# A change to a kernel

A Trainium2 kernel in raw Bass. Each change is traced through the code before it is run; then its result is given, and at the end why.

## The inputs

From the reference program:

~~~python
D_MODEL = 1024
BATCH = 1
SEQ = 256
DEPTH = 2
DEC_BATCH = 8
DEC_SEQ = 4
PAST_LEN = 2048
PAGE_SIZE = 128
MIX_WIDTH = D_MODEL
CONV_WIDTH = MIX_WIDTH // 2
CONV_K = 3
DN_HEADS = 4
DN_HEAD_DIM = (MIX_WIDTH - CONV_WIDTH) // DN_HEADS
DN_WIDTH = DN_HEADS * DN_HEAD_DIM
DN_CONV_K = 4
DN_CHUNK = 64
D_FF = 2816
N_EXPERTS = 8
TOP_K = 2
D_EXPERT = D_FF // 2
N_DENSE = (DEPTH + 1) // 2
N_MOE = DEPTH // 2
DEEPNORM_ALPHA = (2.0 * DEPTH) ** 0.25
DEEPNORM_BETA = (8.0 * DEPTH) ** -0.25
LN_EPS = 1e-5
RMS_EPS = 1e-6
OFF_CB = 0
OFF_CC = OFF_CB + CONV_WIDTH
OFF_CH = OFF_CC + CONV_WIDTH
OFF_QKV = OFF_CH + CONV_WIDTH
OFF_Z = OFF_QKV + 3 * DN_WIDTH
OFF_BETA = OFF_Z + DN_WIDTH
OFF_A = OFF_BETA + DN_HEADS
P_TOTAL = OFF_A + DN_HEADS
kernel_name = 'hymba_conv_gdn_deepnorm_adaln_step'
F32 = jnp.float32
_drawn_inputs = setup_inputs
def setup_inputs(seed: int = 0) -> dict:
    key = jax.random.key(seed)
    ks = jax.random.split(key, 32)
    nrm = jax.random.normal
    d = D_MODEL
    dt = jnp.exp(jax.random.uniform(ks[10], (DEPTH, DN_HEADS), F32, np.log(1e-3), np.log(1e-1)))
    return {
        'x_prompt': nrm(ks[0], (BATCH, SEQ, d), F32),
        'x_sample': nrm(ks[1], (DEC_BATCH, DEC_SEQ, d), F32),
        'state_conv': nrm(ks[2], (DEPTH, DEC_BATCH, CONV_K - 1, CONV_WIDTH), F32),
        'state_dn_conv': nrm(ks[3], (DEPTH, DEC_BATCH, DN_CONV_K - 1, 3 * DN_WIDTH), F32),
        'state_dn': 0.1 * nrm(ks[4], (DEPTH, DEC_BATCH, DN_HEADS, DN_HEAD_DIM, DN_HEAD_DIM), F32),
        'c_prompt': nrm(ks[5], (BATCH, d), F32),
        'c_sample': nrm(ks[6], (DEC_BATCH, d), F32),
        'w_in': nrm(ks[7], (DEPTH, d, P_TOTAL), F32) * d ** -0.5,
        'conv_w': nrm(ks[8], (DEPTH, CONV_K, CONV_WIDTH), F32) * CONV_K ** -0.5,
        'dn_conv_w': nrm(ks[9], (DEPTH, DN_CONV_K, 3 * DN_WIDTH), F32) * DN_CONV_K ** -0.5,
        'a_log': jnp.log(jax.random.uniform(ks[11], (DEPTH, DN_HEADS), F32, 1.0, 16.0)),
        'dt_bias': dt + jnp.log(-jnp.expm1(-dt)),
        'dn_norm_w': 1.0 + 0.02 * nrm(ks[12], (DEPTH, DN_HEAD_DIM), F32),
        'w_out': nrm(ks[13], (DEPTH, MIX_WIDTH, d), F32) * MIX_WIDTH ** -0.5 * DEEPNORM_BETA,
        'w_ada': nrm(ks[14], (DEPTH, d, 6 * d), F32) * d ** -0.5 * 0.2,
        'b_ada': 0.02 * nrm(ks[15], (DEPTH, 6 * d), F32),
        'ln_g': 1.0 + 0.02 * nrm(ks[16], (DEPTH, 2, d), F32),
        'ln_b': 0.02 * nrm(ks[17], (DEPTH, 2, d), F32),
        'w_ff_gate': nrm(ks[18], (N_DENSE, d, D_FF), F32) * d ** -0.5,
        'w_ff_up': nrm(ks[19], (N_DENSE, d, D_FF), F32) * d ** -0.5,
        'w_ff_down': nrm(ks[20], (N_DENSE, D_FF, d), F32) * D_FF ** -0.5 * DEEPNORM_BETA,
        'w_router': nrm(ks[21], (N_MOE, d, N_EXPERTS), F32) * d ** -0.5,
        'b_router': 0.01 * nrm(ks[22], (N_MOE, N_EXPERTS), F32),
        'w_exp_gate': nrm(ks[23], (N_MOE, N_EXPERTS, d, D_EXPERT), F32) * d ** -0.5,
        'w_exp_up': nrm(ks[24], (N_MOE, N_EXPERTS, d, D_EXPERT), F32) * d ** -0.5,
        'w_exp_down': nrm(ks[25], (N_MOE, N_EXPERTS, D_EXPERT, d), F32) * D_EXPERT ** -0.5 * DEEPNORM_BETA,
    }
def setup_inputs(seed=0):
    import zlib
    import numpy as np
    out = dict(_drawn_inputs(seed))
    spreads = {}
    factors = {'dn_norm_w': 7.359, 'b_router': 4.078}
    for name, (base, spread) in spreads.items():
        noise = np.random.default_rng([zlib.crc32(name.encode()), seed]).standard_normal(out[name].shape)
        drawn = base * np.exp(spread * noise) if base else spread * noise
        out[name] = jnp.asarray(drawn.astype(out[name].dtype))
    for name, factor in factors.items():
        out[name] = (out[name] * factor).astype(out[name].dtype)
    return out
~~~

## The kernel

This version passes the check below. Parts that the changes do not touch are left out, as marked.

~~~python
from contextlib import ExitStack
import concourse.bass as bass
from concourse import mybir
F32 = mybir.dt.float32
F32R = mybir.dt.float32r
ALU = mybir.AluOpType
ACT = mybir.ActivationFunctionType
AX_X = mybir.AxisListType.X
P = 128
D = 1024
KT = D // P
NP_ = 256
# ... lines 13 to 15 left out
N = NP_ + NS
# ... lines 17 to 30 left out
DX = FF // 2
XT = DX // P
# ... lines 33 to 44 left out
ADA_CB = 6 * D // 512
# ... lines 46 to 48 left out
XUP = 2 * XCB
XD_K = [6, XT - 6]
XDB = D // 256
# ... lines 52 to 54 left out
TT = 96
NTT = N // TT
# ... lines 57 to 73 left out
NSLOT = sum(w_ for _, _, w_ in SLOTS)
TILES = {r: [i for i, t in enumerate(SLOTS) if t[0] == r] for r in range(DENSE, NE)}
WMAX = max(CAPS[DENSE:])
UG_CUT = (0, 336, NSLOT)
# ... lines 78 to 120 left out
def steps_of():
# ... lines 122 to 139 left out
    for l in range(DEPTH):
# ... lines 141 to 239 left out
        one('c0')
        filler()
        one('c1')
# ... lines 243 to 283 left out
def banks_of(step):
# ... lines 285 to 322 left out
    if k == 'c0':
        return one(7, 2, 3)
    if k == 'c1':
# ... lines 326 to 387 left out
def program(nc, ins, outs, steps=None):
    steps = STEPS if steps is None else steps
    with ExitStack() as ctx:
# ... lines 391 to 393 left out
        def S(name):
            if name not in sems:
                sems[name] = ctx.enter_context(nc.semaphore(name))
            return sems[name]
        bank = [ctx.enter_context(nc.psum_tensor(f"bank{i}", [P, 512], F32)) for i in range(8)]
# ... lines 399 to 507 left out
        XIN = at("XIN", 0, [P, 3, D])
        PIN = at("PIN", 3 * D, [P, 3, P])
        CIN = at("CIN", 3 * D + 3 * P, [1 + NSEQ, D])
        CSI = at("CSI", 3 * D + 3 * P + D, [1 + NSEQ, D])
        ROW = at("ROW", 3 * D + 3 * P + 2 * D, [1, 16])
        PBR = at("PBR", 3 * D + 3 * P + 2 * D + 16, [P, 2, 2, H])
        PTM = at("PTM", 3 * D + 3 * P + 2 * D + 32, [P, 4, H])
        XSQ = at("XSQ", TT_O, [P, KT, N])
        LNM = at("LNM", TT_O + KT * N, [P, N])
        LNR = at("LNR", TT_O + KT * N + N, [P, N])
        WTM = at("WTM", TT_O + KT * N + 2 * N, [P, 2, NS])
        UAB = at("UAB", TT_O + KT * N + 2 * N + 2 * NS, [P, 2, KT, 1 + NSEQ])
        XAB = at("XAB", TT_O + KT * N + 2 * N + 2 * NS + 2 * KT * (1 + NSEQ), [P, 2, KT])
        HH = at("HH", 0, [P, FT, N], F32R)
        HL = at("HL", FT * N, [P, FT, N], F32R)
        SG = at("SG", 2 * FT * N, [P, 2, N])
        HF = at("HF", 2 * FT * N + 2 * N, [P, 2, N])
        WR = at("WR", QD_O, [P, KT, NE])
        BR = at("BR", QD_O + KT * NE, [1, NE])
        WTM2 = at("WTM2", 2 * FT * N + 4 * N, [P, 2, NS])
        def at_m(name, off, shape, dt=F32):
            n = 1
            for x in shape[1:]:
                n *= x
            assert mask_at + 4 * (off + n) <= limit, (name, mask_at + 4 * (off + n) - limit)
            return nc.alloc_sbuf_tensor_at(name, shape, dt, offset=mask_at + 4 * off)
        raw_x = [raw[:, i, :] for i in range(RAW)]
        lo_x = []
        for i in range(RAW):
            lo_x.append(nc.alloc_sbuf_tensor_at(f"lo_raw{i}", [P, BLK], F32R, offset=raw_at + 4 * BLK * i))
        for i in range(SPLIT):
            raw_x.append(nc.alloc_sbuf_tensor_at(f"raw_lo{i}", [P, BLK], F32, offset=lo_at + 4 * BLK * i))
            lo_x.append(lo[i])
# ... lines 541 to 548 stand in the diff
        YSL = at_m("YSL", 4096, [P, 2, D], F32R)
        XSG = at_m("XSG", o, [P, 2, N]); o += 2 * N
        XHF = at_m("XHF", o, [P, 2, N]); o += 2 * N
        GB = at_m("GB", o, [P, N]); o += N
        hi_x = list(hi)
        for i in (2, 3):
            hi_x.append(at_m(f"hi{i}", o, [P, BLK], F32R)); o += BLK
        ST = at_m("ST", o, [P, len(SLOTS), N], F32R); o += len(SLOTS) * N
        UG = at_m("UG", o, [P, KT, NSLOT]); o += KT * NSLOT
        OH = at_m("OH", o, [TT, NTT, NSLOT], F32R)
        DG = at_m("DG", o + (NTT * NSLOT + 7) // 8 * 8, [TT, DENSE, NTT, TT])
        UGH = at_m("UGH", o, [P, KT, WMAX], F32R)
        UGL = at_m("UGL", o + KT * WMAX, [P, KT, WMAX], F32R); o += 2 * KT * WMAX
        YTM2 = at_m("YTM2", o, [P, 2, NS]); o += 2 * NS
        HHX = nc.alloc_sbuf_tensor_at("HHX", [P, XT, WMAX], F32R, offset=uh_at)
        HLX = nc.alloc_sbuf_tensor_at("HLX", [P, XT, WMAX], F32R, offset=ul_at)
        HRX = nc.alloc_sbuf_tensor_at("HRX", [P, XT, WMAX], F32, offset=uh_at)
        LG = at_m("LG", o, [NE, N]); o += N
        IOTA = at_m("IOTA", o, [TT, WMAX]); o += WMAX
        IDX = at_m("IDX", o, [P, NE]); o += NE
        PR = at_m("PR", o, [TT, NTT, NE]); o += NTT * NE
        EQ = at_m("EQ", o, [TT, NTT, NE]); o += NTT * NE
        SEL = at_m("SEL", o, [TT, NTT, NE]); o += NTT * NE
        SE2 = at_m("SE2", o, [TT, NTT, NE]); o += NTT * NE
        POSM = at_m("POSM", o, [TT, NTT, NE]); o += NTT * NE
        POSR = at_m("POSR", o, [TT, NTT, NE]); o += NTT * NE
        GATR = at_m("GATR", o, [TT, NTT, NE]); o += NTT * NE
        PP = at_m("PP", o, [TT, NTT, NE, NE]); o += NTT * NE * NE
        RNK = at_m("RNK", o, [TT, NE, NE]); o += NE * NE
        RNX = at_m("RNX", o, [TT, NE, NE]); o += NE * NE
        KEY = at_m("KEY", o, [TT, NE]); o += NE
        NLE = at_m("NLE", o, [TT, NE]); o += NE
        RED = at_m("RED", o, [TT, 8]); o += 8
        EID = at_m("EID", o, [TT, NE], mybir.dt.int32); o += NE
        GSL = at_m("GSL", o, [P, len(SLOTS)]); o += len(SLOTS)
        YO = at("YO", 0, [P, 3, D])
# ... lines 585 to 587 left out
        def turned(r, ci):
# ... lines 589 to 591 left out
            for f in range(0, CHUNK[ci], 2):
                n_f = min(2, CHUNK[ci] - f)
                out.append((slice(4 * ci + f, 4 * ci + f + n_f), slice(0, w_),
                            bank[b0 + f // 2][:, 0:n_f * w_].rearrange("p (f w) -> p f w", f=n_f)))
            return out
        def x_lo(dve, g):
            dve.wait_ge(S("x_hi_made"), g + 1)
            if g in REST:
                dve.wait_ge(S("rest_mm"), REST.index(g) + 1)
            dve.tensor_tensor(lo_x[g % XRAW][:, 0:XG[g][2] * XG[g][3]], x_raw(g),
                              hi_x[g % XSPLIT][:, 0:XG[g][2] * XG[g][3]].bitcast(F32),
                              ALU.subtract).then_inc(S("x_lo_made"), 1)
# ... lines 604 to 616 left out
        def _(sp):
# ... lines 618 to 630 left out
            def step(s, i, base):
# ... lines 632 to 700 left out
                elif k == 'moe':
                    wg, wu, wd = ins['w_exp_gate'], ins['w_exp_up'], ins['w_exp_down']
                    for g, (r, b, kk, w_) in enumerate(XG):
# ... lines 704 to 716 left out
                        elif r < DENSE:
                            k0, c0 = XD_K[0] * P * (b % 2), (b - XUP) // 2 * 256
                            src = wd[0, bass.ds(eid, 1), k0:k0 + kk * P, c0:c0 + w_]
# ... lines 720 to 783 left out
        def _(pe):
# ... lines 785 to 816 left out
            def rest_block(g):
# ... lines 818 to 825 left out
                if b < SUP:
                    ci, up, half = b // 4, b // 2 % 2, b % 2
                    x_, to = UG[:, 4 * half:4 * half + 4, SLOTS[i][1]:SLOTS[i][1] + n_], 2 * up + 1
# ... lines 829 to 847 left out
                for k in range(kk):
                    for q, (c0, c1) in enumerate(columns(i, w_)):
                        mm = pe.matmul(bank[to][n_ * q:n_ * q + n_, 0:c1 - c0], x_[:, k, :], w[:, k, c0:c1],
# ... lines 851 to 859 left out
            def step(s, i, base):
# ... lines 861 to 994 left out
                elif k == 'att' or k == 'kk':
# ... lines 996 to 999 left out
                    for q, b in enumerate((6, 7, 2) if k == 'att' else (3, 6, 7)):
                        fill(base, b)
                        for x, u in enumerate([4 * q + y for y in range(4)] if q < 2 else [8]):
# ... lines 1003 to 1005 left out
                            else:
                                cols = slice((u % 2) * P, (u % 2) * P + P)
# ... lines 1008 to 1050 left out
                elif k == 'c0':
# ... lines 1052 to 1071 left out
                elif k == 'c1':
# ... lines 1073 to 1192 left out
                elif k == 'moe':
# ... lines 1194 to 1202 left out
                            pe.wait_ge(S("u_made"), QTR * (2 * l + 1) + d // 2 + 1)
                        mm = pe.matmul(bank[6][0:NE, 0:N], WR[:, d, :], U32[:, d, :], start=(d == 0), stop=(d == KT - 1))
                    mm.then_inc(S("logits_made"), 1)
                    for c in range(NTT):
                        for half in range(2):
                            for j in range(4):
                                mm = pe.transpose(bank[2 * c + half][0:TT, j * P:j * P + P],
                                                  U32[:, 4 * half + j, c * TT:c * TT + TT], ident[:, :])
                            mm.then_inc(S("ut_full"), 1)
                    pe.wait_ge(S("logits_copied"), 1)
                    pe.wait_ge(S("iota_made"), 1)
                    for c in range(NTT):
                        pe.matmul(bank[7][0:TT, NE * c:NE * c + NE], LG[:, c * TT:c * TT + TT], ident[0:NE, 0:NE],
                                  start=True, stop=False)
                        mm = pe.matmul(bank[7][0:TT, NE * c:NE * c + NE], ones[0:1, 0:TT], BR[0:1, :], start=False, stop=True)
                    mm.then_inc(S("logits_turned"), 1)
                    pe.wait_ge(S("sel_made"), 1)
                    for c in range(NTT):
                        mm = pe.matmul(bank[6][0:TT, 4 * NE:5 * NE], ones[0:TT, 0:TT], SEL[:, c, :],
                                       start=(c == 0), stop=(c == NTT - 1))
                    mm.then_inc(S("counted"), 1)
                    for c in range(NTT):
                        for c2 in range(c):
                            pe.matmul(bank[7][0:TT, NE * c:NE * c + NE], ones[0:TT, 0:TT], SEL[:, c2, :],
                                      start=(c2 == 0), stop=False)
                        mm = pe.matmul(bank[7][0:TT, NE * c:NE * c + NE], tri[0:TT, 0:TT], SEL[:, c, :],
                                       start=(c == 0), stop=True)
                    mm.then_inc(S("placed"), 1)
# ... lines 1231 to 1249 stand in the diff
                            pe.wait_ge(S("st_read"), i - 1)
                        for c in range(NTT):
                            for q in range(SPREAD[i]):
                                if SPREAD[i] == 1:
                                    pe.transpose(bank[6 + i % 2][0:w_, c * TT:c * TT + TT],
                                                 OH[:, c, off:off + w_].bitcast(F32), ident[0:TT, 0:TT])
                                else:
                                    pe.matmul(bank[6 + i % 2][w_ * q:w_ * q + w_, c * TT:c * TT + TT],
                                              OH[:, c, off:off + w_].bitcast(F32), ident[0:TT, 0:TT], start=True, stop=True)
                        for c in range(NTT):
                            for q in range(SPREAD[i]):
                                mm = pe.matmul(bank[6 + i % 2][w_ * q:w_ * q + w_, N:N + 1], OH[:, c, off:off + w_].bitcast(F32),
                                               GATR[:, c, r:r + 1], start=(c == 0), stop=(c == NTT - 1))
                        mm.then_inc(S("st_full"), 1)
                    for g in range(XFIRST[DENSE]):
                        r, b, kk, w_ = XG[g]
                        j = b // 2
                        if b == XUP - 2:
                            pe.wait_ge(S("x_gate_read"), r * XCB + j)
                            pe.wait_ge(S("dg_made"), 1)
                            for c in range(NTT):
                                mm = pe.matmul(bank[1][:, c * TT:c * TT + TT], ones[0:TT, :],
                                               DG[:, r, c, :], start=True, stop=True)
                            mm.then_inc(S("gb_summed"), 1)
                        rest_due(g)
                        pe.wait_ge(S("x_lo_made"), g + 1)
                        if b < XUP:
                            if j > 0 or r > 0:
                                pe.wait_ge(S("x_gate_read") if b % 2 == 0 else S("x_up_read"), r * XCB + j)
                            for t in range(w_ // P):
                                mm = x_tiles(2 * (b % 2) + t, t, g, UH, UL)
                        else:
                            cb = (b - XUP) // 2
                            k0 = XD_K[0] * (b % 2)
                            if b < XUP + 2:
# ... lines 1285 to 1296 stand in the diff
                        n0 = 3 * (r - DENSE) + ci
                        pe.wait_ge(S("slot_hf_made"), n0 + 1)
                        if ci == 0 and r > DENSE:
                            pe.wait_ge(S("ysl_made"), halves_of(2 * (r - DENSE)))
                        if ci == 1:
                            pe.wait_ge(S("slot_hl_made"), n0)
                        if ci == 2:
                            pe.wait_ge(S("slot_sg_made"), n0 + 1)
                        if len(TILES[r]) > 1:
                            pe.wait_ge(S("rest_hx_made"), n0 + 1)
                        b0 = 0 if ci == 2 else 4
                        i = TILES[r][0]
                        w_ = SLOTS[i][2]
                        for f in range(CHUNK[ci]):
                            mm = pe.transpose(bank[b0 + f // 2][:, f % 2 * w_:f % 2 * w_ + w_],
                                              HFX[0:w_, 0, f * P:f * P + P], ident[0:w_, 0:w_])
                        mm.then_inc(S("ht_full"), 1)
                    def turn_rest(r, ci):
                        rs = r - DENSE
                        i = TILES[r][1]
                        pe.wait_ge(S("rest_hf_made"), 3 * rs + ci + 1)
                        if ci == 0:
                            pe.wait_ge(S("ysl_made"), halves_of(2 * rs))
                        if ci == 1:
                            pe.wait_ge(S("slot_hl_made"), 3 * rs + 1)
                            pe.wait_ge(S("rest_hx_made"), 3 * rs + 1)
                        if ci == 2:
                            pe.wait_ge(S("slot_sg_made"), 3 * rs + 3)
                        for j, fs in enumerate(rest_tiles(i, ci)):
# ... lines 1326 to 1405 left out
        def _(act):
# ... lines 1407 to 1416 left out
            def x_hi(g):
                q = g % XSPLIT
                act.wait_ge(S(f"x_full{g % XRAW}"), 16 * (g // XRAW + 1))
                if g >= XSPLIT:
                    act.wait_ge(S("x_mm"), g - XSPLIT + 1)
                act.activation(hi_x[q][:, 0:XG[g][2] * XG[g][3]], x_raw(g), ACT.Copy).then_inc(S("x_hi_made"), 1)
# ... lines 1423 to 1440 left out
            def step(s, i, base):
# ... lines 1442 to 1444 left out
                if k == 'start':
                    act.wait_ge(S("c_loaded"), 32)
                    act.activation(CSI[:, :], CIN[:, :], ACT.Silu).then_inc(S("c_silu"), 1)
                    for d in range(1, KT, 2):
                        got(base, d)
                        act.copy(xT[:, d, :], bank[d][:, 0:N]).then_inc(read[d], 1)
# ... lines 1451 to 1454 left out
                elif k == 'ada':
# ... lines 1456 to 1458 left out
                    act.copy(adas[:, :], bank[4][:, :]).then_inc(read[4], 1)
# ... lines 1460 to 1469 left out
                elif k == 'ba':
                    got(base, 7)
                    act.copy(pb[:, 0:N - NS], bank[7][:, 0:NP_])
                    act.copy(pb[:, NP_:NP_ + P].rearrange("p (h t) -> p h t", h=H), rep(bank[7][:, NP_:N], 1, H)).then_inc(read[7], 1)
                elif k in ('pt', 'wo'):
                    t = s[3]
                    b = t
                    if k == 'pt':
                        what, blk_ = W_IN[s[2]]
                        if what in 'qkv':
                            j = (blk_ - 6) * 2 + t
                            got(base, b)
                            act.copy(EXT[:, j, DK - 1:DK - 1 + NP_], bank[b][:, 0:NP_])
                            mm = act.copy(EXT[:, j, DS0:].rearrange("p (s t) -> p s t", s=NSEQ)[:, :, DK - 1:],
# ... lines 1484 to 1488 left out
                        elif what == 'c':
                            got(base, b)
                            act.wait_ge(read[t], base[t])
                            act.copy(CTM[:, t, :], bank[b][:, 0:N]).then_inc(read[b], 1)
# ... lines 1493 to 1526 left out
                elif k == 'st_out':
                    q = s[2]
                    got(base, 5)
                    act.copy(NST[:, q * 512:q * 512 + 512], bank[5][0:27, :]).then_inc(read[5], 1)
# ... lines 1531 to 1547 left out
                elif k == 'mt':
                    for q, b in enumerate((2, 3, 6)):
                        got(base, b)
                        us = slice(4 * q, 4 * q + 4) if q < 2 else slice(8, 9)
                        w_ = (us.stop - us.start) * P
                        act.copy(MT[:, us, :], bank[b][:, 0:w_]).then_inc(read[b], 1)
                elif k == 'wt':
# ... lines 1555 to 1558 left out
                    act.copy(WM[:, :, :, 0:NT], bank[3][:, 0:P].rearrange("p (h q t) -> p h q t", h=H, q=NSEQ)).then_inc(read[3], 1)
                elif k == 'c0':
                    got(base, 7)
                    act.copy(OT[:, :, 0:P], bank[7][:, :].rearrange("p (h t) -> p h t", h=H)).then_inc(read[7], 1)
                elif k == 'c2':
                    got(base, 7)
                    act.copy(OT[:, :, P:NP_], bank[7][:, :].rearrange("p (h t) -> p h t", h=H)).then_inc(read[7], 1)
# ... lines 1566 to 1576 left out
                elif k == 'cs_out':
                    got(base, 6)
                    act.copy(NSC[:, :], bank[6][0:18, :]).then_inc(read[6], 1)
# ... lines 1580 to 1595 left out
                elif k == 'lnv':
                    rsqrt(LNR, (7,), base, 1.0 / D, 0, "ln_rstd")
# ... lines 1598 to 1601 left out
                        act.wait_ge(S("ffn_mm"), r * 6 + (b + 1))
                        hb = m + b + 2
                        act.wait_ge(S(f"raw_full{(n + b + 2) % RAW}"), r * 16 + 16 * ((n + b + 2) // RAW + 1))
                        act.activation(hi[hb % SPLIT][:, :], raw[:, (n + b + 2) % RAW, :], ACT.Copy).then_inc(S("hi_made"), 1)
                        c = r * 3 + b // 2
                        if b % 2 == 0:
                            if b >= 2 or not isinstance(r, int) or r > 0:
                                act.wait_ge(S("ffn_up_read"), c)
                            for t in range(2):
                                mm = act.activation(SG[:, t, :], bank[t][:, 0:N], ACT.Silu)
                            mm.then_inc(S("ffn_gate_read"), 1)
                        else:
                            act.wait_ge(S("hf_made"), c + 1)
                            act.activation(HH[:, bass.ds(c * 2, 2), :], HF[:, :, :], ACT.Copy).then_inc(S("hh_made"), 1)
                    for r in range(UP_ROUNDS):
                        for b in range(6):
                            after(r, b)
                            if r == 0 and b == 0:
                                scale_x(XAB)
                    for b in range(6 * UP_ROUNDS, 2 * UP_CB):
                        after(0, b)
                    for b in range(2 * UP_CB, FFN_BLOCKS):
                        act.wait_ge(S("ffn_mm"), b + 1)
                        if m + b + 2 < splits:
                            hi_part(m + b + 2)
                elif k == 'moe':
                    act.wait_ge(S("iota_full"), 1)
                    act.copy(IOTA[:, :], bank[7][0:TT, P:P + WMAX]).then_inc(S("iota_made"), 1)
                    act.wait_ge(S("logits_made"), 1)
# ... lines 1631 to 1637 stand in the diff
                    act.activation(PR[:, :, :], PR[:, :, :], ACT.Exp).then_inc(S("router_exp"), 1)
                    for x in range(2, 6):
                        ut_hi(x)
# ... lines 1641 to 1656 stand in the diff
                        if b < XUP and b % 2 == 0:
                            act.wait_ge(S("x_mm"), g + 1)
                            for t in range(n_t):
                                mm = act.activation(XSG[:, t, :], bank[t][:, 0:N], ACT.Silu)
                            mm.then_inc(S("x_gate_read"), 1)
                        elif b < XUP:
                            act.wait_ge(S("xhf_made"), r * XCB + (j + 1))
                            act.activation(XHH[:, 2 * j:2 * j + n_t, :], XHF[:, 0:n_t, :], ACT.Copy).then_inc(S("xhh_made"), 1)
                        if r == 0 and 1 <= b <= len(SLOTS):
                            i = b - 1
                            n_ = SLOTS[i][2] * SPREAD[i]
                            act.wait_ge(S("st_full"), i + 1)
                            act.copy(ST[0:n_, i, :], bank[6 + i % 2][0:n_, 0:N])
                            act.copy(GSL[0:n_, i:i + 1], bank[6 + i % 2][0:n_, N:N + 1]).then_inc(S("st_read"), 1)
                        if r == DENSE - 1 and b == XUP + 1:
                            act.activation(UGH[:, :, 0:min(P, CAPS[DENSE])], UG[:, :, 0:min(P, CAPS[DENSE])], ACT.Copy).then_inc(S("ugh_made"), 1)
                    for g in range(XFIRST[DENSE], NX):
                        r, b, kk, w_ = XG[g]
                        rs = r - DENSE
                        if g + 3 < NX:
                            x_hi(g + 3)
                        if b in (6, 10, 14):
                            ci = (b - 6) // 4
                            act.wait_ge(S("ht_full"), 3 * rs + ci + 1)
                            for v, w_, src in turned(r, ci):
                                mm = act.activation(HHX[:, v, w_], src, ACT.Copy)
                            mm.then_inc(S("slot_hh_made"), 1)
                        if len(TILES[r]) > 1 and b in (4, 8, 12):
# ... lines 1685 to 1693 left out
                        if len(TILES[r]) > 1 and b in (0, 4, 8):
# ... lines 1695 to 1698 left out
                            for n_, c0, c1 in boxes(TILES[r][1], w_):
                                mm = act.activation(SGX[0:n_, 1, c0:c1], bank[1][0:n_, c0:c1], ACT.Silu)
# ... lines 1701 to 1708 left out
                        if b == 13 and r + 1 < NE:
                            act.wait_ge(S("x_mm"), XFIRST[r] + SUP)
                            w_ = min(P, CAPS[r + 1])
                            v = slice(SLOT_OFF[r + 1], SLOT_OFF[r + 1] + w_)
                            act.activation(UGH[:, :, 0:w_], UG[:, :, v], ACT.Copy).then_inc(S("ugh_made"), 1)
# ... lines 1714 to 1721 left out
                elif k == 'out':
                    for c in range(3):
                        rows = min(P, N - c * P)
                        for half in range(2):
                            b = OUT_BANKS[2 * c + half]
                            got(base, b)
                            act.copy(YO[0:rows, c, half * 512:half * 512 + 512], bank[b][0:rows, :]).then_inc(read[b], 1)
# ... lines 1729 to 1735 left out
        def _(dve):
# ... lines 1737 to 1755 left out
            def make_u(U, fac, add, q):
                d = slice(2 * q, 2 * q + 2)
# ... lines 1758 to 1766 left out
            def u_low(l, q):
                dve.wait_ge(S("uh_made"), QTR * l + q + 1)
                v = slice(2 * q, 2 * q + 2)
                dve.tensor_tensor(UL[:, v, :], U32[:, v, :], UH[:, v, :].bitcast(F32), ALU.subtract).then_inc(S("u_split"), 1)
            def low(n, m, r, b):
# ... lines 1772 to 1774 left out
                dve.tensor_tensor(lo[s_][:, 0:cols], raw[:, (n + b) % RAW, 0:cols],
                                  hi[s_][:, 0:cols].bitcast(F32), ALU.subtract).then_inc(S("lo_made_dve"), 1)
            dve.wait_ge(S("ident_made"), 1)
            def step(s, i, base):
# ... lines 1779 to 1845 left out
                elif k in ('pt', 'wo'):
# ... lines 1847 to 1858 left out
                    else:
                        what, blk_ = W_IN[s[2]]
                        if what == 'h':
                            j = (blk_ - 4) * 2 + t
                            got(base, b)
                            for x, (dst, sl) in enumerate(zip(halves(CH[:, j, :], CK - 1), (slice(0, NP_), slice(NP_, N)))):
# ... lines 1865 to 1920 left out
                elif k == 'gs':
# ... lines 1922 to 1924 left out
                    then(dve.tensor_tensor(w(160), w(176), w(144), ALU.subtract))
# ... lines 1926 to 1932 left out
                    for u in range(NU):
                        src = bank[(3, 6, 7)[u // 4]][:, (u % 4) * P:(u % 4) * P + P]
                        dve.tensor_scalar(GS[:, u, :], src, w(144 + u, 1), 0.0, ALU.subtract, ALU.max)
                        op = dve.tensor_scalar(GI[:, u, :], src, w(144 + u, 1), 0.0, ALU.subtract, ALU.min)
# ... lines 1937 to 1967 left out
                elif k == 'att':
                    for q, b in enumerate((6, 7, 2)):
                        got(base, b)
                        us = slice(4 * q, 4 * q + 4) if q < 2 else slice(8, 9)
# ... lines 1972 to 1987 left out
                elif k == 'tm':
                    then(dve.tensor_tensor(Tm[:, :, :], M[:, :, :], rep(lev[1][:, :], 1, NU), ALU.mult))
                    then(dve.tensor_tensor(Tm[:, :, :], rep(ident[:, :], 1, NU), Tm[:, :, :], ALU.subtract))
                    dve.wait_ge(read[6], base[6])
                    then(dve.tensor_tensor(TTm[:, :, :], MT[:, :, :], rep(lev1T[:, :], 1, NU), ALU.mult))
                    dve.tensor_tensor(TTm[:, :, :], rep(ident[:, :], 1, NU), TTm[:, :, :], ALU.subtract).then_inc(S("t_made"), 1)
# ... lines 1994 to 2001 left out
                elif k == 'Y':
                    b, bt, us = GRP[s[3]]
                    n_ = len(us)
                    for t_, bb in ((Tm, b), (TTm, bt)):
# ... lines 2006 to 2009 left out
                        dve.tensor_tensor(v, v, bank[bb][:, 0:n_ * P].rearrange("p (u t) -> p u t", t=P),
                                          ALU.subtract).then_inc(read[bb], 1)
# ... lines 2012 to 2016 left out
                elif k == 'c0':
# ... lines 2018 to 2021 left out
                elif k == 'c1':
# ... lines 2023 to 2026 left out
                    dve.tensor_tensor(V[:, DEC, :], bank[3][:, 0:P], WQ[:, 0, :], ALU.subtract).then_inc(read[3], 1)
# ... lines 2028 to 2042 left out
                elif k == 'su':
                    q = s[2]
                    s4 = slice(4 * q, 4 * q + 4)
# ... lines 2046 to 2064 left out
                elif k == 'lnm':
                    got(base, 6)
                    dve.tensor_scalar(LNM[:, :], bank[6][:, 0:N], 1.0 / D, None, ALU.mult).then_inc(read[6], 1)
                    dve.wait_ge(read[6], base[6] + 1)
                    for q in range(QTR):
                        v = xT[:, 2 * q:2 * q + 2, :]
                        dve.tensor_tensor(v, v, rep(LNM[:, :], 1, 2), ALU.subtract).then_inc(S("x_centred"), 1)
# ... lines 2072 to 2118 left out
                elif k == 'ffn':
                    def finish(r, c):
# ... lines 2121 to 2133 left out
                        dve.tensor_tensor(HL[:, bass.ds(j * 2, 2), :], HF[:, :, :], HH[:, bass.ds(j * 2, 2), :].bitcast(F32),
                                          ALU.subtract).then_inc(S("h_split"), 1)
# ... lines 2136 to 2147 left out
                                low(n, m, 0, b)
                        dve.wait_ge(S("ffn_mm"), 2 * UP_CB + 3 * cb + 3)
                        for t in range(2):
                            last = add_scaled(bank[4 * (cb % 2) + t], 2 * cb + t, l, 5, WTM2[:, t, :])
                        last.then_inc(S(f"down_read{cb % 2}"), 1)
                    dve.wait_ge(S("down_read1"), 3)
                    dve.nop().then_inc(S("x_added"), 1)
                elif k == 'moe':
                    for j in range(NE):
                        dve.memset(IDX[:, j:j + 1], float(NE - j))
                    dve.wait_ge(S("logits_turned"), 1)
                    lg = bank[7][0:TT, 0:NTT * NE].rearrange("p (c j) -> p c j", c=NTT)
                    red = RED[:, 0:NTT]
                    then(dve.tensor_reduce(red, lg, AX_X, ALU.max))
                    dve.tensor_tensor(PR[:, :, :], lg, rep(red, 2, NE), ALU.subtract).then_inc(S("logits_shifted"), 1)
                    dve.wait_ge(S("router_exp"), 1)
                    then(dve.tensor_reduce(red, PR[:, :, :], AX_X, ALU.add))
                    then(dve.reciprocal(red, red))
                    then(dve.tensor_tensor(PR[:, :, :], PR[:, :, :], rep(red, 2, NE), ALU.mult))
                    for which, src, dst in ((0, PR, SEL), (1, SE2, SE2)):
                        if which:
                            then(dve.scalar_tensor_tensor(SE2[:, :, :], SEL[:, :, :], -2.0, PR[:, :, :], ALU.mult, ALU.add))
                        then(dve.tensor_reduce(red, src[:, :, :], AX_X, ALU.max))
                        then(dve.tensor_tensor(EQ[:, :, :], src[:, :, :], rep(red, 2, NE), ALU.is_equal))
                        then(dve.tensor_tensor(EQ[:, :, :], EQ[:, :, :], rep(IDX[0:TT, :], 1, NTT), ALU.mult))
                        then(dve.tensor_reduce(red, EQ[:, :, :], AX_X, ALU.max))
                        then(dve.tensor_tensor(dst[:, :, :], EQ[:, :, :], rep(red, 2, NE), ALU.is_equal))
                    then(dve.tensor_tensor(SEL[:, :, :], SEL[:, :, :], SE2[:, :, :], ALU.add))
# ... lines 2176 to 2184 stand in the diff
                    idx = IDX[0:TT, :]
                    then(dve.scalar_tensor_tensor(KEY[:, :], bank[6][0:TT, 4 * NE:5 * NE], float(NE), idx, ALU.mult, ALU.add))
                    then(dve.tensor_tensor(RNX[:, :, :], rep(KEY[:, :], 1, NE), rep(KEY[:, :], 2, NE), ALU.is_le))
                    then(dve.tensor_reduce(NLE[:, :], RNX[:, :, :], AX_X, ALU.add))
                    then(dve.tensor_tensor(RNK[:, :, :], rep(NLE[:, :], 1, NE), rep(idx, 2, NE), ALU.is_equal))
                    then(dve.tensor_tensor(RNX[:, :, :], RNK[:, :, :], rep(idx, 1, NE), ALU.mult))
                    then(dve.tensor_reduce(RED[:, :], RNX[:, :, :], AX_X, ALU.add))
                    dve.tensor_scalar(EID[:, :], RED[:, :], -1.0, float(NE), ALU.mult, ALU.add).then_inc(S("experts_ranked"), 1)
                    dve.wait_ge(S("placed"), 1)
                    then(dve.tensor_tensor(POSM[:, :, :], bank[7][0:TT, 0:NTT * NE].rearrange("p (c j) -> p c j", c=NTT),
                                           SEL[:, :, :], ALU.mult))
                    rank_of = rep(RNK[:, :, :], 1, NTT)
                    then(dve.tensor_tensor(PP[:, :, :, :], rank_of, rep(POSM[:, :, :], 2, NE), ALU.mult))
                    then(dve.tensor_reduce(POSR[:, :, :], PP[:, :, :, :], AX_X, ALU.add))
                    for r in range(DENSE, NE):
                        op = dve.tensor_tensor(OH[:, :, SLOT_OFF[r]:SLOT_OFF[r] + CAPS[r]], rep(IOTA[:, 0:CAPS[r]], 1, NTT),
                                               rep(POSR[:, :, r], 2, CAPS[r]), ALU.is_equal)
# ... lines 2202 to 2207 stand in the diff
                    then(dve.tensor_tensor(PR[:, :, :], PR[:, :, :], rep(red, 2, NE), ALU.mult))
                    then(dve.tensor_tensor(PP[:, :, :, :], rank_of, rep(PR[:, :, :], 2, NE), ALU.mult))
                    then(dve.tensor_reduce(GATR[:, :, :], PP[:, :, :, :], AX_X, ALU.add))
                    for c in range(NTT):
                        op = dve.tensor_tensor(DG[:, :, c, :], rep(ident[0:TT, 0:TT], 1, DENSE),
# ... lines 2213 to 2229 stand in the diff
                            dve.wait_ge(S("x_mm"), g + 1)
                            dve.wait_ge(S("x_gate_read"), r * XCB + (j + 1))
                            if j > 0:
                                dve.wait_ge(S("xh_split"), r * XCB + j)
                            for t in range(n_t):
                                op = dve.tensor_tensor(XHF[:, t, :], XSG[:, t, :], bank[2 + t][:, 0:N], ALU.mult)
                            op.then_inc(S("x_up_read"), 1)
                            dve.wait_ge(S("x_up_read"), r * XCB + (j + 1))
                            dve.nop().then_inc(S("xhf_made"), 1)
                            dve.wait_ge(S("xhh_made"), r * XCB + (j + 1))
                            dve.tensor_tensor(XHL[:, 2 * j:2 * j + n_t, :], XHF[:, 0:n_t, :],
                                              XHH[:, 2 * j:2 * j + n_t, :].bitcast(F32), ALU.subtract).then_inc(S("xh_split"), 1)
                        elif b >= XUP and b % 2 == 1:
                            cb = (b - XUP) // 2
                            dve.wait_ge(S("x_mm"), g + 1)
                            dve.wait_ge(S("gb_made"), r + 1)
                            for t in range(2):
                                op = dve.tensor_tensor(XHF[:, t, :], bank[4 + 2 * (cb % 2) + t][:, 0:N], GB[:, :], ALU.mult)
                            op.then_inc(S("y_scaled"), 1)
                            dve.wait_ge(S("y_scaled"), r * XDB + (cb + 1))
                            for t in range(2):
                                op = add_scaled(XHF[:, t, :], 2 * cb + t, l, 5, YTM2[:, t, :])
                            then(op)
                        if r == DENSE - 1 and b == XUP + 2:
                            dve.wait_ge(S("ugh_made"), 1)
                            w_ = min(P, CAPS[DENSE])
                            dve.tensor_tensor(UGL[:, :, 0:w_], UG[:, :, 0:w_],
                                              UGH[:, :, 0:w_].bitcast(F32), ALU.subtract).then_inc(S("ugl_made"), 1)
# ... lines 2258 to 2262 left out
                    for g in range(XFIRST[DENSE], NX):
# ... lines 2264 to 2267 left out
                        for x in lows_due(g):
                            x_lo(dve, x)
                        if len(TILES[r]) > 1 and b in (2, 6, 10):
# ... lines 2271 to 2275 left out
                            for n_, c0, c1 in boxes(TILES[r][1], w_):
                                op = dve.tensor_tensor(HFX[0:n_, 1, c0:c1], SGX[0:n_, 1, c0:c1], bank[3][0:n_, c0:c1], ALU.mult)
# ... lines 2278 to 2287 left out
                        if b in (6, 10, 14):
                            ci = (b - 6) // 4
                            dve.wait_ge(S("slot_hh_made"), 3 * rs + ci + 1)
                            for v, w_, src in turned(r, ci):
                                op = dve.tensor_tensor(HLX[:, v, w_], src, HHX[:, v, w_].bitcast(F32), ALU.subtract)
                            op.then_inc(S("slot_hl_made"), 1)
                        if b == 14 and r + 1 < NE:
                            dve.wait_ge(S("ugh_made"), rs + 2)
                            w_ = min(P, CAPS[r + 1])
                            v = slice(SLOT_OFF[r + 1], SLOT_OFF[r + 1] + w_)
                            dve.tensor_tensor(UGL[:, :, 0:w_], UG[:, :, v], UGH[:, :, 0:w_].bitcast(F32),
                                              ALU.subtract).then_inc(S("ugl_made"), 1)
                        if b in (16, 17):
                            h = b - 16
                            dve.wait_ge(S("ysh_made"), 2 * rs + h + 1)
                            for t, i in enumerate(TILES[r]):
                                n_, c = SLOTS[i][2] * SPREAD[i], 512 // SPREAD[i]
                                v = slice(c * h, c * h + c)
                                dve.scalar_tensor_tensor(YSL[0:n_, t, v], bank[(4 if h else 6) + t][0:n_, 0:c],
                                                         GSL[0:n_, i:i + 1], YSH[0:n_, t, v].bitcast(F32),
                                                         ALU.mult, ALU.subtract).then_inc(S("ysl_made"), 1)
# ... lines 2309 to 2316 left out
_OUTS = [(1, NP_, D), (NSEQ, NT, D), (DEPTH, 1, CK - 1, CW), (DEPTH, 1, DK - 1, QT * P), (DEPTH, 1, H, P, P),
# ... lines 2318 to 2334 left out
~~~

## The check

Each version is built for the chip and then run in the instruction-level simulator with its race detector on. The run must end, and the outputs must be finite and agree with the reference within bounds. A version can fail by a data race, a semaphore race, a deadlock, NaN or inf, wrong values, a read of memory that it has not written, or a refusal by the build. The simulator fills memory that was never written with NaN and refuses most reads of bytes that still belong to an earlier tile.

## Change 1, to the kernel above

~~~diff
--- before.py
+++ after.py
@@ -541,8 +541,8 @@
         o = 0
         XHH = at_m("XHH", o, [P, XT, N], F32R); o += XT * N
         XHL = at_m("XHL", o, [P, XT, N], F32R); o += XT * N
-        UTH = at_m("UTH", 0, [TT, NTT, D], F32R)
-        UTL = at_m("UTL", NTT * D, [TT, NTT, D], F32R)
+        UTH = at_m("UTH", 0, [TT, KT, NTT, P], F32R)
+        UTL = at_m("UTL", XT * N, [TT, KT, NTT, P], F32R)
         SGX = at_m("SGX", 0, [P, 2, 512])
         HFX = at_m("HFX", 1024, [P, 2, 512])
         YSH = at_m("YSH", 2048, [P, 2, D], F32R)
@@ -1231,19 +1231,18 @@
                     pe.wait_ge(S("uth_made"), 6)
                     pe.wait_ge(S("utl_made"), 6)
                     pe.wait_ge(S("onehot_made"), 1)
-                    for u in range(2 * KT):
+                    def gather(u):
                         d, c0, c1 = u // 2, UG_CUT[u % 2], UG_CUT[u % 2 + 1]
-                        if u >= 6:
-                            pe.wait_ge(S("ug_read_dve" if u % 2 else "ug_read_act"), (u - 6) // 2 + 1)
+                        pe.wait_ge(S("ug_read_dve" if u % 2 else "ug_read_act"), u // 2)
                         for c in range(NTT):
-                            pe.matmul(bank[u % 6][:, 0:c1 - c0], UTH[:, c, d * P:d * P + P], OH[:, c, c0:c1],
+                            pe.matmul(bank[4 + u % 2][:, 0:c1 - c0], UTH[:, d, c, :], OH[:, c, c0:c1],
                                       start=(c == 0), stop=False)
-                            mm = pe.matmul(bank[u % 6][:, 0:c1 - c0], UTL[:, c, d * P:d * P + P], OH[:, c, c0:c1],
+                            mm = pe.matmul(bank[4 + u % 2][:, 0:c1 - c0], UTL[:, d, c, :], OH[:, c, c0:c1],
                                            start=False, stop=(c == NTT - 1))
                         mm.then_inc(S("ug_full"), 1)
+                    for u in range(4):
+                        gather(u)
                     pe.wait_ge(S("u_split"), QTR * (l + 1))
-                    pe.wait_ge(S("ug_read_act"), KT)
-                    pe.wait_ge(S("ug_read_dve"), KT)
                     def slot_masks(i):
                         r, off, w_ = SLOTS[i]
                         if i >= 2:
@@ -1285,12 +1284,17 @@
                                 pe.wait_ge(S("xh_split"), r * XCB + (XD_K[0] // 2 if b == XUP else XCB))
                             if r == 0 and b == XUP:
                                 pe.wait_ge(S("st_read"), len(SLOTS))
+                                pe.wait_ge(S("ug_read_act"), KT)
+                                pe.wait_ge(S("ug_read_dve"), KT)
                             if b % 2 == 0 and (cb > 1 or r > 0):
                                 pe.wait_ge(S("y_scaled"), r * XDB + (cb - 1))
                             for t in range(2):
                                 mm = x_tiles(4 + 2 * (cb % 2) + t, t, g, XHH[:, k0:k0 + kk, :], XHL[:, k0:k0 + kk, :],
                                              b % 2 == 0, b % 2 == 1)
                         mm.then_inc(S("x_mm"), 1)
+                        if r == 0 and 1 <= b < KT - 1:
+                            gather(2 * b + 2)
+                            gather(2 * b + 3)
                         if r == 0 and 1 <= b <= len(SLOTS):
                             slot_masks(b - 1)
                     def turn_h(r, ci):
@@ -1631,7 +1635,7 @@
                     act.copy(LG[:, :], bank[6][0:NE, 0:N]).then_inc(S("logits_copied"), 1)
                     def ut_hi(x):
                         act.wait_ge(S("ut_full"), x + 1)
-                        act.copy(UTH[:, x // 2, x % 2 * 512:x % 2 * 512 + 512], bank[x][0:TT, :]).then_inc(S("uth_made"), 1)
+                        act.copy(UTH[:, x % 2 * 4:x % 2 * 4 + 4, x // 2, :], bank[x][0:TT, :].rearrange("p (j n) -> p j n", j=4)).then_inc(S("uth_made"), 1)
                     ut_hi(0)
                     ut_hi(1)
                     act.wait_ge(S("logits_shifted"), 1)
@@ -1641,16 +1645,21 @@
                     scale_x(XAB)
                     act.wait_ge(S("x_scaled"), 2 * l + 2)
                     act.wait_ge(S("nst_stored"), 32 * DEPTH)
-                    for u in range(0, 2 * KT, 2):
+                    def gathered(u):
                         act.wait_ge(S("ug_full"), u + 1)
-                        act.copy(UG[:, u // 2, 0:UG_CUT[1]], bank[u % 6][:, 0:UG_CUT[1]]).then_inc(S("ug_read_act"), 1)
-                        if u in (6, 10, 14):
-                            x_hi((u - 6) // 4)
+                        act.copy(UG[:, u // 2, 0:UG_CUT[1]], bank[4][:, 0:UG_CUT[1]]).then_inc(S("ug_read_act"), 1)
+                    x_hi(0)
+                    gathered(0)
+                    gathered(2)
+                    x_hi(1)
+                    x_hi(2)
                     for g in range(XFIRST[DENSE]):
                         r, b, kk, w_ = XG[g]
                         x_hi(g + 3)
                         j = b // 2
                         n_t = w_ // P
+                        if r == 0 and 1 <= b < KT - 1:
+                            gathered(2 * b + 2)
                         if b == XUP - 2:
                             act.wait_ge(S("gb_summed"), r + 1)
                             act.copy(GB[:, :], bank[1][:, 0:N]).then_inc(S("gb_made"), 1)
@@ -2176,9 +2185,9 @@
                     dve.nop().then_inc(S("sel_made"), 1)
                     def ut_lo(x):
                         dve.wait_ge(S("uth_made"), x + 1)
-                        v = slice(x % 2 * 512, x % 2 * 512 + 512)
-                        dve.tensor_tensor(UTL[:, x // 2, v], bank[x][0:TT, :], UTH[:, x // 2, v].bitcast(F32),
-                                          ALU.subtract).then_inc(S("utl_made"), 1)
+                        v = slice(x % 2 * 4, x % 2 * 4 + 4)
+                        dve.tensor_tensor(UTL[:, v, x // 2, :], bank[x][0:TT, :].rearrange("p (j n) -> p j n", j=4),
+                                          UTH[:, v, x // 2, :].bitcast(F32), ALU.subtract).then_inc(S("utl_made"), 1)
                     ut_lo(0)
                     ut_lo(1)
                     dve.wait_ge(S("counted"), 1)
@@ -2202,6 +2211,7 @@
                     op.then_inc(S("onehot_made"), 1)
                     for x in range(2, 6):
                         ut_lo(x)
+                    x_lo(dve, 0)
                     then(dve.tensor_tensor(PR[:, :, :], PR[:, :, :], SEL[:, :, :], ALU.mult))
                     then(dve.tensor_reduce(red, PR[:, :, :], AX_X, ALU.add))
                     then(dve.reciprocal(red, red))
@@ -2213,17 +2223,20 @@
                                                rep(GATR[:, c, 0:DENSE], 2, TT), ALU.mult)
                     op.then_inc(S("dg_made"), 1)
                     dve.wait_ge(S("x_scaled"), 2 * l + 2)
-                    for u in range(1, 2 * KT, 2):
+                    def gathered(u):
                         dve.wait_ge(S("ug_full"), u + 1)
                         dve.tensor_copy(UG[:, u // 2, UG_CUT[1]:UG_CUT[2]],
-                                        bank[u % 6][:, 0:UG_CUT[2] - UG_CUT[1]]).then_inc(S("ug_read_dve"), 1)
-                        if u in (9, 13):
-                            x_lo(dve, (u - 9) // 4)
+                                        bank[5][:, 0:UG_CUT[2] - UG_CUT[1]]).then_inc(S("ug_read_dve"), 1)
+                    gathered(1)
+                    gathered(3)
+                    x_lo(dve, 1)
                     x_lo(dve, 2)
                     for g in range(XFIRST[DENSE]):
                         r, b, kk, w_ = XG[g]
                         for x in lows_due(g):
                             x_lo(dve, x)
+                        if r == 0 and 1 <= b < KT - 1:
+                            gathered(2 * b + 3)
                         j = b // 2
                         n_t = w_ // P
                         if b < XUP and b % 2 == 1:
~~~

### Trace

1. The hunks, in order.
- Allocation: `UTH` and `UTL` become `[TT, KT, NTT, P]`; `UTL` moves from offset `NTT * D` to `XT * N`.
- PE gather: becomes `gather(u)` on banks `4 + u % 2`, waiting for `ug_read_*` at `u // 2`; only u = 0..3 run before the loop; the waits `ug_read_act`/`ug_read_dve >= KT` leave.
- PE loop: those two waits return at `r == 0 and b == XUP`; `gather(2b+2)`, `gather(2b+3)` follow block b = 1..6.
- ACT `ut_hi`: new layout.
- ACT `gathered(u)` reads bank 4; new order with `x_hi(0..2)`; later calls stand in the loop.
- DVE `ut_lo`: new layout.
- DVE `x_lo(dve, 0)` moves before the `PR` work.
- DVE `gathered(u)` reads bank 5; later calls stand in the loop.

2. Constants. `DX` = 1408, `XT` = 11, `KT` = 8. N = 256 + 32 = 288, `NTT` = 3. The loop uses `2 * j:2 * j + n_t` over 11 tiles, so `XCB` = 6 and `XUP` = 12. `XHH` covers words [0, 3168), `XHL` [3168, 6336). `UTH` is 8·3·128 = 3072 words at [0, 3072); `UTL` is [3168, 6240). Both lie inside `XHH` and `XHL`, so no space is added. Slab d of `UTH` is [384d, 384d+384); tiles 2j, 2j+1 of `XHH` are [576j, 576j+576). `UTL` and `XHL` have the same relation, shifted by 3168.

3. Layout. Bank x = 2c + half holds, in column block j, the transpose of `U32[:, 4 * half + j, c * TT:...]`. `ut_hi` writes `UTH[:, x % 2 * 4 + j, x // 2, :]`, which is d = 4·half + j and c. `gather` reads `UTH[:, d, c, :]`, a contiguous [96, 128] float32r operand. `ut_lo` indexes alike. All six writes precede the reads through `uth_made >= 6` and `utl_made >= 6`. The values gathered are the old ones.

4. Do `XHH` writes overrun `UTH` slabs that a later gather still reads? ACT writes `XHH[:, 2j:2j+n_t]` at odd b = 2j+1 after `xhf_made >= j+1`. DVE raises `xhf_made` after `x_mm >= g + 1` and after its own `gathered(2b+3)`, which stands earlier in that trip.
- j=0, b=1: the write covers [0, 576), slabs 0 and 1. `gathered(5)` waits `ug_full >= 6`, so u = 0..5 (d ≤ 2) are complete.
- j=1, b=3: [576, 1152), slabs 1 and 2. `ug_full >= 10` gives d ≤ 4.
- j=2, b=5: [1152, 1728), slabs 3 and 4. `ug_full >= 14` gives d ≤ 6.
- j=3, b=7: [1728, 2304), slabs 4 and 5. DVE passed `gathered(15)` at b=6, `ug_full >= 16`, so all gathers are done; j=4 and j=5 follow.

The increment rides on the last matmul of each gather, and the Trainium skill, page "TensorE: Matmul & The Clock Gate", states that matmuls end in program order. A slab is written only after its readers finish. The remaining gathers at j=0 read slab 3 upward, from word 1152, which the write does not reach; at j=1 they start at 1920, at j=2 at 2688. `XHL` is written by DVE later in the same trip, behind the same `ug_full` waits, so `UTL` is covered with the same numbers.

5. Banks 4 and 5. `gather(u)` waits for count `u // 2`: u=0 and u=1 wait for 0; u=2 needs ACT's copy of u=0; u=5 needs two DVE copies (u=1, 3); u=15 needs seven (u=1..13). Each is the last reader of that bank. Earlier content of banks 4 and 5 (x = 4, 5) was read under `uth_made`/`utl_made >= 6`. The up blocks write banks 0..3, `slot_masks` banks 6 and 7, and the gate sum bank 1. The down blocks write `4 + 2 * (cb % 2) + t` from b = 12, where the waits for `KT` now stand; ACT and DVE each make 2 + 6 = 8 increments. The `else` branch holding those waits is reached at `b == XUP`. ACT reads only bank 4 and DVE only bank 5. `rest_due(g)` is left out; `rest_block` reads `UG` of slots that belong to ranks from `DENSE` on.

6. The removed waits before the loop. They protected banks 0..3 from the up blocks; gathers no longer use those banks, and their `ut` readers are covered by the waits for 6. `UTH`/`UTL` are handled in step 4. `OH` shares bytes with `UGH`, written by ACT at `r == DENSE - 1 and b == XUP + 1`, after ACT's `gathered(14)` and its `xhf_made` wait at b=7, behind `ug_full >= 16`. The read of `UG[:, :, 0:128]` there follows ACT's copies into `UG` with waits and many instructions between; PE's `x_mm` chain through `ug_read_act >= KT` at b=12 is not waited on by ACT's gate blocks until a later one, which exists when `DENSE` > 1. In the passing version the gate wait at g=0 gave that order. `x_hi(g + 3)` waits `x_mm >= g + 3 - XSPLIT + 1`; with four `hi_x` buffers that is `x_mm >= 13` at g=13, which includes block 12 and closes the question for `DENSE` = 1 as well.

7. Deadlock, start. ACT `x_hi(0)` needs only the `x_full0` DMA; the SP conditions are left out. DVE `x_lo(dve, 0)` waits for `x_hi_made >= 1` after `ut_lo(5)`. ACT reaches `x_hi(0)` after `ut_hi(5)`, `scale_x` and `nst_stored`. The body of `scale_x` is left out; DVE itself waits on `x_scaled` only afterwards. PE runs u=0, 1, then needs ACT `gathered(0)` and DVE `gathered(1)`; neither waits on anything later in PE. `hi_x[0..2]` are written earlier than before but still after `act.wait_ge(S("nst_stored"), ...)`.

8. Deadlock, loop. After block 1 PE issues `gather(4)` (ACT count 2, met) and `gather(5)` (DVE count 2, met), then `slot_masks(0)`. ACT at b=1: `x_hi(4)` needs `x_mm >= 1`; `gathered(4)` needs `ug_full >= 5`; `xhf_made >= 1` needs DVE `gathered(5)` and `x_mm >= 2`, all available. Block 2 needs `x_gate_read >= 1` (ACT b=0) and `x_lo_made >= 3`, made before the loop. `gather(6)` needs ACT's b=1 copy. ACT at b=2 waits `ug_full >= 7` before the Silu; PE needs that Silu only at block 4. Block 3 needs `x_up_read >= 1` from DVE b=1. `gather(9)` needs DVE's b=2 copy. At b=6, `gather(14)` and `gather(15)` need the b=5 copies. `slot_masks(i)` at b = i+1 needs `st_read >= i - 1`, made by ACT at b = i-1 after `xhf_made`, which depends on gathers already issued. `lows_due(g)` is left out; a low due at trip g precedes `gathered`, and PE waits on it only at a later block. No cycle shows.

9. Semaphores. `ug_full`, `ug_read_act` and `ug_read_dve` each have one incrementing engine and totals 16, 8 and 8, as before; there is one MoE layer. `x_hi_made` and `x_lo_made` keep the order g = 0, 1, 2, 3.

10. Weighing. The layouts agree, the banks are guarded, and no printed wait closes a cycle. The riskiest new access is ACT's `XHH` write over live `UTH` bytes; DVE's `dve.wait_ge(S("ug_full"), u + 1)` ahead of `xhf_made` closes it on every trip. Residual doubt lies in the unseen `rest_due`, `lows_due` and `scale_x`. The version is expected to pass.

Verdict before the run: it passes the check (chance of passing: 77 in 100).

### Result

The version passed the check. It also gave the right result on a Trainium2 chip.

## Why change 1 passed

A near version failed with a data race:

~~~text
RaceCondition: Single-core race (core 0)
READ(UTH_121) without proper synchronization with prior op WRITE(XHH_119) which is Activation instruction #423, but this READ is only synchronized with Activation instructions through #422.
Prior Instruction I-10176 : ACT Activation wait:S[xhf_made]>=1 out=[dt.float32r@XHH_119_set:[[3168, 128], [1, 576]]] in=[dt.float32@XHF_128_set:[[576, 128], [1, 576]], 0, 1, 0] func=ActivationFunctionType.Copy  update:S[xhh_made]++1
[cut]
~~~

From that version to this one (the hunks that bear on the fault; 4 others are left out):

~~~diff
--- before.py
+++ after.py
@@ -542,6 +542,6 @@
         XHH = at_m("XHH", o, [P, XT, N], F32R); o += XT * N
         XHL = at_m("XHL", o, [P, XT, N], F32R); o += XT * N
-        UTH = at_m("UTH", 0, [TT, NTT, D], F32R)
-        UTL = at_m("UTL", NTT * D, [TT, NTT, D], F32R)
+        UTH = at_m("UTH", 0, [TT, KT, NTT, P], F32R)
+        UTL = at_m("UTL", XT * N, [TT, KT, NTT, P], F32R)
         SGX = at_m("SGX", 0, [P, 2, 512])
         HFX = at_m("HFX", 1024, [P, 2, 512])
@@ -1236,11 +1236,11 @@
                         pe.wait_ge(S("ug_read_dve" if u % 2 else "ug_read_act"), u // 2)
                         for c in range(NTT):
-                            pe.matmul(bank[4 + u % 2][:, 0:c1 - c0], UTH[:, c, d * P:d * P + P], OH[:, c, c0:c1],
+                            pe.matmul(bank[4 + u % 2][:, 0:c1 - c0], UTH[:, d, c, :], OH[:, c, c0:c1],
                                       start=(c == 0), stop=False)
-                            mm = pe.matmul(bank[4 + u % 2][:, 0:c1 - c0], UTL[:, c, d * P:d * P + P], OH[:, c, c0:c1],
+                            mm = pe.matmul(bank[4 + u % 2][:, 0:c1 - c0], UTL[:, d, c, :], OH[:, c, c0:c1],
                                            start=False, stop=(c == NTT - 1))
                         mm.then_inc(S("ug_full"), 1)
-                    gather(0)
-                    gather(1)
+                    for u in range(4):
+                        gather(u)
                     pe.wait_ge(S("u_split"), QTR * (l + 1))
                     def slot_masks(i):
@@ -1293,7 +1293,7 @@
                                              b % 2 == 0, b % 2 == 1)
                         mm.then_inc(S("x_mm"), 1)
-                        if r == 0 and 1 <= b < KT:
-                            gather(2 * b)
-                            gather(2 * b + 1)
+                        if r == 0 and 1 <= b < KT - 1:
+                            gather(2 * b + 2)
+                            gather(2 * b + 3)
                         if r == 0 and 1 <= b <= len(SLOTS):
                             slot_masks(b - 1)
@@ -1636,5 +1636,5 @@
                     def ut_hi(x):
                         act.wait_ge(S("ut_full"), x + 1)
-                        act.copy(UTH[:, x // 2, x % 2 * 512:x % 2 * 512 + 512], bank[x][0:TT, :]).then_inc(S("uth_made"), 1)
+                        act.copy(UTH[:, x % 2 * 4:x % 2 * 4 + 4, x // 2, :], bank[x][0:TT, :].rearrange("p (j n) -> p j n", j=4)).then_inc(S("uth_made"), 1)
                     ut_hi(0)
                     ut_hi(1)
@@ -2234,6 +2236,6 @@
                         for x in lows_due(g):
                             x_lo(dve, x)
-                        if r == 0 and 1 <= b < KT:
-                            gathered(2 * b + 1)
+                        if r == 0 and 1 <= b < KT - 1:
+                            gathered(2 * b + 3)
                         j = b // 2
                         n_t = w_ // P
~~~

The risk is that `UTH` shares words with `XHH` (both at offset 0) while gathers now run inside the loop that fills `XHH`. The rule comes from the code: a gather's slab must be read before an `XHH` write reaches it.

In the near version `UTH` is `[TT, NTT, D]`. The first write, I-10176 (`xhf_made>=1`, 576 words), covers chunk c = 0 of d = 0..3 and part of d = 4. DVE's `gathered(2 * b + 1)` had only waited for `ug_full >= 4`, so d ≤ 1. The reader is cut from the message. It is likely `gather(4)`, reading words [256, 384) after `ug_read_act >= 2`, which fits "through #422". No added wait could restore those bytes.

Here `UTH` is `[TT, KT, NTT, P]`, so slab d is [384d, 384d+384). The writes at b = 1, 3, 5 end at 576, 1152 and 1728. `dve.wait_ge(S("ug_full"), u + 1)` in `gathered(2 * b + 3)` precedes `xhf_made` with 6, 10 and 14, and unread slabs start at 1152, 1920 and 2688. The Trainium skill, page "TensorE: Matmul & The Clock Gate", states that matmuls end in program order, so each count covers earlier gathers.

The original kernel finished all gathers before the loop. By count the layout alone would suffice (not run).

The trace in hindsight. The forecast was right. Step 4 decided it: it set each `XHH` write against the `UTH` slabs and the `ug_full` count ahead of `xhf_made`, the very pair on which the near version raced.

Step 2 inferred N, `XCB` and `XUP` from left-out lines; the message's 3168 and 576 confirm `XT * N` and 2·N. Steps 6 and 8 guessed `XSPLIT` = 4, step 6 took `min(P, CAPS[DENSE])` as 128, and step 8's claim on `lows_due` rested on unseen code. The completed run without a race report settles the doubts on `rest_due`, `lows_due` and `scale_x` for the check.

To carry over. When readers of a buffer move into the loop that writes another tensor over the same words, list per trip the word range written and the ranges still unread under the semaphore count that precedes the write. The index order of the aliased buffer decides whether those ranges meet.
